# A change to a kernel

A Trainium2 kernel in raw Bass. Each change is traced through the code before it is run; then its result is given, and at the end why.

## The inputs

From the reference program:

~~~python
D_MODEL = 1024
BATCH = 1
SEQ = 256
DEPTH = 2
GRID_W = 64
CTX_LEN = 256
D_MIX = 1024
HEAD_DIM = 64
EPS = 1e-6
A_GROUPS = 4
A_WIDTH = A_GROUPS * HEAD_DIM
CHUNK = 128
B_HEADS = 8
B_KV_HEADS = 2
B_GROUP = B_HEADS // B_KV_HEADS
B_WIDTH = B_HEADS * HEAD_DIM
B_KV_WIDTH = B_KV_HEADS * HEAD_DIM
Q_BLOCK = 128
ATTN_SCALE = HEAD_DIM ** -0.5
ROPE_THETA = 10000.0
HALF_ROT = HEAD_DIM // 2
ROPE_FREQS = HALF_ROT // 2
C_HEADS = 4
C_WIDTH = C_HEADS * HEAD_DIM
M_CHUNK = 128
F_BIAS_LO = 3.0
F_BIAS_HI = 6.0
SPLIT_SIZES = (A_WIDTH, A_WIDTH, A_WIDTH,
               B_WIDTH, B_KV_WIDTH, B_KV_WIDTH, B_WIDTH,
               C_WIDTH, C_WIDTH, C_WIDTH, C_WIDTH, C_WIDTH, 4 * C_HEADS)
D_IN = 3 * A_WIDTH + 2 * B_WIDTH + 2 * B_KV_WIDTH + 5 * C_WIDTH + 4 * C_HEADS
N_MIXERS = 4
N_HEADS = D_MODEL // HEAD_DIM
RMS_EPS = 1e-6
NEG_INF = -1e30
ATTN_QBLOCK = 128
MOBA_BLOCK = 256
MOBA_TOPK = 3
MOBA_QCHUNK = 32
MLA_HEADS = N_HEADS
MLA_Q_LORA = 3 * D_MODEL // 8
def setup_inputs(seed=0):
    out = dict(first_inputs(seed))
    for name, value in second_inputs(seed + 1).items():
        if name != "x":
            out[name + "_2"] = value
    return out
def setup_inputs(seed=0):
    import zlib
    import numpy as np
    out = dict(_drawn_inputs(seed))
    spreads = {}
    factors = {'b_ada': 4.994,
     'g_norm': 6.622,
     'b_s': 8.0,
     'g_q': 8.0,
     'g_k': 8.0,
     'g_head': 8.0,
     'norm_mix_2': 5.507,
     'norm_final_2': 2.846,
     'b_q_norm_2': 8.0,
     'b_kv_norm_2': 8.0,
     'ffn_conv_b_2': 3.706}
    for name, (base, spread) in spreads.items():
        noise = np.random.default_rng([zlib.crc32(name.encode()), seed]).standard_normal(out[name].shape)
        drawn = base * np.exp(spread * noise) if base else spread * noise
        out[name] = jnp.asarray(drawn.astype(out[name].dtype))
    for name, factor in factors.items():
        out[name] = (out[name] * factor).astype(out[name].dtype)
    return out
~~~

## The kernel

This version passes the check below. Parts that the changes do not touch are left out, as marked.

~~~python
from contextlib import ExitStack
import numpy as np
import concourse.bass as bass
from concourse import mybir
F32 = mybir.dt.float32
F32R = mybir.dt.float32r
ALU = mybir.AluOpType
ACT = mybir.ActivationFunctionType
AXX = mybir.AxisListType.X
P = 128
D = 1024
KD = D // P
# ... lines 13 to 28 left out
    at = 0
# ... lines 30 to 38 left out
    at = 0
# ... lines 40 to 94 left out
class Signals:
# ... lines 96 to 98 left out
        self.seen, self.alias = {}, {}
    def sem(self, kind):
        if kind not in self.sems:
            self.sems[kind] = self.ctx.enter_context(self.nc.semaphore(kind))
            self.value[kind] = 0
        return self.sems[kind]
    def raises(self, key, by=1):
        sem = self.sem(key[0])
        self.value[key[0]] += by
        assert key not in self.reached, key
        self.reached[key] = self.value[key[0]]
        return sem, by
    def when(self, key):
        return self.sem(key[0]), 1 if self.known is None else self.known[key]
    def due(self, eng, *keys):
        points = []
        for key in keys:
            while not isinstance(key, list) and key in self.alias:
                key = self.alias[key]
            if isinstance(key, list):
                points += self.due(eng, *key)
            elif key is not None:
                sem, value = self.when(key)
                who = (str(eng.engine), key[0])
                if self.seen.get(who, 0) < value:
                    self.seen[who] = value
                    points.append((sem, value))
        return points
class Use:
    def __init__(self, mem, name, n, fill, free, before):
        self.mem, self.empty = mem, before
        self.full = (f"{name}_filled_by_{fill}", n)
        self.read = {who: (f"{name}_read_by_{who}", n) for who in free}
        self.freed = list(self.read.values())
class Buffer:
    def __init__(self, name, mem):
        self.name, self.mem, self.n, self.before = name, mem, 0, []
# ... lines 136 to 138 left out
        self.before = u.freed
# ... lines 140 to 154 left out
def program(nc, known, stream, vecs, con, x_in, gate_w, gate_b, b_s, w_s, out):
    with ExitStack() as ctx:
        sg = Signals(nc, ctx, known)
        raises, when, due, alias = sg.raises, sg.when, sg.due, sg.alias
        kdup_read, gm_mixed = [None], {}
        def sb(name, shape, dt=F32):
            return ctx.enter_context(nc.sbuf_tensor(name, shape, dt))
# ... lines 162 to 187 left out
        STAT = sb("STAT", [P, 8, 2, 4])
# ... lines 189 to 204 left out
        def con_(name):
            return C[:, CON[name][0]:CON[name][1]]
# ... lines 207 to 293 left out
        def tick(who):
            return raises((f"{who}_step", sg.value.get(f"{who}_step", 0) + 1))
        def ticked(who):
            return sg.sem(f"{who}_step"), sg.value[f"{who}_step"]
# ... lines 298 to 302 left out
        def setup():
            s = stage("setup")
            def dve(e):
# ... lines 306 to 309 left out
                nc.vector.memset(MPREV[:], 0.0).then_inc(*tick("dve"))
                e.wait_ge(*ticked("dve"))
                e.wait_ge(*when(("small_loaded", "all")))
                for l in range(2):
                    g = vec("g_qk", 2 * l)
                    nc.vector.tensor_scalar(g, g, HD ** -0.5, None, ALU.mult).then_inc(*tick("dve"))
                    e.wait_ge(*ticked("dve"))
# ... lines 317 to 323 left out
        def modulation(l, part, cs, room):
# ... lines 325 to 349 left out
            def dve(e):
# ... lines 351 to 357 left out
                nc.vector.tensor_tensor(MOD[:, l, KD * part:KD * (part + 1)],
                                        u.mem[:, 0:2 * KD].rearrange("p (j v) -> p j v", v=2), bias,
                                        ALU.add).then_inc(*raises(u.read["dve"]))
                if part == 1:
                    for point in due(e, u.freed):
                        e.wait_ge(*point)
                    for v in range(2):
                        nc.vector.scalar_tensor_tensor(GAIN[:, l, v, :], MOD[:, l, KD:2 * KD, v], 1.0,
                                                       vec("g_norm", KD * l, KD), ALU.add,
                                                       ALU.mult).then_inc(*raises(("gain_made", l, v)))
# ... lines 368 to 372 left out
        def norm(name, src, nk, n, width, ready, gain, shift=None, dst=0, op_free=None, in_place=False,
# ... lines 374 to 383 left out
            parts = [(v, slice(256 * v, 256 * (v + 1))) for v in range(nv)]
# ... lines 385 to 429 left out
            def dve(e):
# ... lines 431 to 434 left out
                for k in range(nk + 2):
# ... lines 436 to 442 left out
                    for v, q in parts:
# ... lines 444 to 446 left out
                        last = v == nv - 1
                        if in_place:
                            ins.then_inc(*raises(ri.read["dve"] if (last and k == nk - 1) else ("normed", name, k, v)))
# ... lines 450 to 480 left out
        def product(name, jobs, op_block, bank=None):
# ... lines 482 to 490 left out
            def fill_bank(e, j):
# ... lines 492 to 502 left out
                if j.turn is not None:
                    t, rows, width = j.turn
# ... lines 505 to 510 left out
            def empty_bank(e, who, j):
# ... lines 512 to 515 left out
                for c, *_ in j.parts:
# ... lines 517 to 543 left out
        def fm_jobs(c, n, who, evict, first_token=0):
# ... lines 545 to 550 left out
        def tm_parts(c, lo, n, tts, at=0):
# ... lines 552 to 557 left out
        def copy_out(who, ins_out, ins_in, func=ACT.Copy, scale=1.0):
# ... lines 559 to 561 left out
        def projections(l, op_block):
# ... lines 563 to 585 left out
            gates = Job([], "dve",
                        lambda e, u: nc.vector.tensor_tensor(
                            GATE[:], u.mem[:, 0:64].rearrange("p (t n) -> p t n", n=16),
                            GB[:, l, :].unsqueeze(1).broadcast_to([P, TT, 16]), ALU.add).then_inc(*raises(u.read["dve"])),
# ... lines 590 to 621 left out
        def qk_heads(l, pr):
# ... lines 623 to 654 left out
            def pe(e):
                for i in range(nb + 1):
                    if i < nb:
# ... lines 658 to 660 left out
                        nc.tensor.matmul(tot[i].mem[:, 0:m], con_("blk"), sq[i].mem[:, 0:m], start=True,
                                              stop=True).then_inc(*raises(tot[i].full))
                    if i == 1:
# ... lines 664 to 666 left out
                        for kv in range(2):
# ... lines 668 to 670 left out
                            nc.tensor.matmul(rot[0][2 * kv].mem[:], con_("dup")[:, half], kn, start=True,
# ... lines 672 to 674 left out
                            nc.tensor.matmul(rot[0][2 * kv + 1].mem[:, 0:SEQ], con_("duprot")[:, half],
                                                  kn[:, 0:SEQ], start=True, stop=True).then_inc(*raises(rot[0][2 * kv + 1].full))
                    elif i > 1:
# ... lines 678 to 680 left out
                        nc.tensor.matmul(r.mem[:, 0:SEQ], con_("rot16"), proj(blocks[i - 1][0])[:, 0, 0:SEQ],
                                              start=True, stop=True).then_inc(*raises(r.full))
            def dve(e):
                for i in range(nb + 1):
                    if i < nb:
# ... lines 686 to 689 left out
                        nc.vector.scalar_tensor_tensor(x, x, g, ri[i].mem[:, 0:m], ALU.mult, ALU.mult).then_inc(*raises(ri[i].read["dve"]))
                    if i == 1:
                        for kv in range(2):
# ... lines 693 to 695 left out
                            nc.vector.tensor_tensor(t.mem[:, 0:SEQ], turned.mem[:, 0:SEQ], con_("sin1"),
                                                         ALU.mult).then_inc(*raises(turned.read["dve"]))
# ... lines 698 to 702 left out
                            nc.vector.tensor_tensor(KDUP[:, kv, 0:SEQ], plain.mem[:, 0:SEQ], con_("cos1"),
                                                         ALU.mult).then_inc(*raises(plain.read["dve"]))
                            for point in due(e, plain.freed, turned.freed):
                                e.wait_ge(*point)
                            nc.vector.tensor_tensor(KDUP[:, kv, 0:SEQ], KDUP[:, kv, 0:SEQ], t.mem[:, 0:SEQ],
                                                         ALU.add).then_inc(*raises(t.read["dve"]))
                    elif i > 1:
# ... lines 710 to 713 left out
                        nc.vector.tensor_tensor(t.mem[:, 0:SEQ], r.mem[:, 0:SEQ], con_("sin1"), ALU.mult).then_inc(*raises(r.read["dve"]))
                        nc.vector.tensor_tensor(x, x, con_("cos1"), ALU.mult).then_inc(*raises(("q_times_cos", l, i)))
                        e.wait_ge(*when(("q_times_cos", l, i)))
                        nc.vector.tensor_tensor(x, x, t.mem[:, 0:SEQ], ALU.add).then_inc(*raises(t.read["dve"]))
# ... lines 718 to 723 left out
        class Unit:
            def __init__(self, h, parts, v, causal):
                self.h, self.parts, self.v, self.causal = h, parts, v, causal
                self.width = sum(p[3] for p in parts) * P
        def attention(name, units, evict_out, ready, readers, scores_bank=None, turned_bank=None):
            alone = scores_bank is None
            s = stage(name) if alone else Piece()
            nu = len(units)
            S, E, TB, PT, O = [], [], [], [], []
            def take_step(i):
# ... lines 734 to 745 stand in the diff
                    s.scored = S[-1].full
                    s.outs = [o.freed for o in O]
            rows = [slice(64 * (u.h % 2), 64 * (u.h % 2) + 64) for u in units]
            def offsets(u):
                at = 0
                for p in u.parts:
                    yield at, p
                    at += p[3] * P
            def scores(e, i):
                u = units[i]
                for point in due(e, ready(u.h), S[i].empty):
                    e.wait_ge(*point)
                n = len(u.parts)
                for j, (at, (q, keys, _, nkb, _)) in enumerate(offsets(u)):
                    mm = nc.tensor.matmul(S[i].mem[:, at:at + nkb * P], q, keys, start=True, stop=True)
                mm.then_inc(*raises(S[i].full))
            def turn(e, i):
                for point in due(e, ("p_normed", name, i), TB[i].empty):
                    e.wait_ge(*point)
                n = units[i].width // P
                for b in range(n):
                    mm = nc.tensor.transpose(TB[i].mem[:, b * P:(b + 1) * P], E[i].mem[:, b * P:(b + 1) * P], ident)
                mm.then_inc(*raises(TB[i].full))
            def weigh(e, i):
                u, o = units[i], O[i // 2]
                for point in due(e, PT[i].full, o.empty):
                    e.wait_ge(*point)
                for at, (_, _, kb, nkb, col) in offsets(u):
                    for b in range(nkb):
                        mm = nc.tensor.matmul(o.mem[rows[i], col:col + P], u.v(kb + b, u.h),
                                              PT[i].mem[:, at + b * P:at + (b + 1) * P], start=(b == 0),
                                              stop=(b == nkb - 1), skip_group_check=True)
                mm.then_inc(*raises(PT[i].read["pe"]))
# ... lines 779 to 798 stand in the diff
                for j, (at, p) in enumerate(offsets(u)):
                    nc.vector.tensor_reduce(STAT[:, i % 8, 0, j:j + 1], S[i].mem[:, at:at + p[3] * P], AXX,
                                                 ALU.max, negate=True).then_inc(*raises(("neg_max", name, i, j)))
            def exps(e, i):
                u = units[i]
                np_ = len(u.parts)
                for point in due(e, E[i].empty, ("neg_max", name, i, np_ - 1)):
                    e.wait_ge(*point)
                if i >= 8:
                    e.wait_ge(*when(("p_normed", name, i - 8)))
                for j, (at, p) in enumerate(offsets(u)):
                    ins = nc.scalar.activation(E[i].mem[:, at:at + p[3] * P], S[i].mem[:, at:at + p[3] * P],
# ... lines 811 to 826 stand in the diff
                    e.wait_ge(*point)
                copy_out(who, PT[i].mem[:, 0:w], TB[i].mem[:, 0:w]).then_inc(*raises(PT[i].full))
            def step(e, who, i):
# ... lines 830 to 859 stand in the diff
            ntt = TT if l == 0 else SEQ // P
            nh = ntt // 2
            n = ntt * P
            sq = [tile.take("act", ("dve",)) for _ in range(nh)]
            bank = [ABANK.take("pe", ("dve",)) for _ in range(2)]
            t1 = [tile.take("dve", ("dve",)) for _ in range(2)]
            av = AV[:, 0:ntt]
            mean, var = RS[:, 0, 0:4 * ntt], RS[:, 1, 0:4 * ntt]
            groups = av.rearrange("p t g d -> p (t g) d")
            def dve(e):
                for point in due(e, pr["av"]):
                    e.wait_ge(*point)
                nc.vector.tensor_reduce(mean, groups, AXX, ALU.add).then_inc(*tick("dve"))
                e.wait_ge(*ticked("dve"))
                nc.vector.tensor_scalar(mean, mean, -1.0 / HD, None, ALU.mult).then_inc(*tick("dve"))
                e.wait_ge(*ticked("dve"))
                nc.vector.tensor_tensor(groups, groups, spread(mean, 4 * ntt, HD), ALU.add).then_inc(*raises(("v_centred", l)))
                for i in range(nh):
                    for point in due(e, sq[i].full):
                        e.wait_ge(*point)
                    nc.vector.tensor_reduce(var[:, 8 * i:8 * i + 8],
                                                 sq[i].mem[:].rearrange("p (g d) -> p g d", d=HD), AXX, ALU.add).then_inc(*raises(sq[i].read["dve"]))
                e.wait_ge(*when(("v_rstd", l)))
                nc.vector.tensor_tensor(groups, groups, spread(var, 4 * ntt, HD), ALU.mult).then_inc(*raises(("v_normed", l)))
                for j in range(2):
                    for point in due(e, bank[j].full, t1[j].empty, ("u_gated", l, j)):
                        e.wait_ge(*point)
                    bias = BS[:, l, j, :].unsqueeze(1).broadcast_to([P, ntt, P])
                    nc.vector.tensor_tensor(t1[j].mem[:, 0:n].rearrange("p (t q) -> p t q", q=P),
                                                 bank[j].mem[:, 0:n].rearrange("p (t q) -> p t q", q=P), bias,
                                                 ALU.add).then_inc(*raises(bank[j].read["dve"]))
# ... lines 891 to 893 left out
                    nc.vector.tensor_tensor(y, y, t1[j].mem[:, 0:n], ALU.mult).then_inc(*raises(t1[j].read["dve"]))
# ... lines 895 to 907 left out
            def pool(e):
                for point in due(e, pr["au"], pr["az"]):
                    e.wait_ge(*point)
                for j in range(2):
                    u, z = proj(AU + j)[:, 0, 0:n], proj(AZ + j)[:, 0, 0:n]
                    nc.gpsimd.tensor_tensor(u, u, z, ALU.mult).then_inc(*raises(("u_gated", l, j)))
# ... lines 914 to 929 left out
        ORDER = ((2, 3, 0, 1), (3, 2, 1, 0))
        def mlstm_gates(l, pr):
# ... lines 932 to 946 left out
            def cumulate(e):
                for point in due(e, ("log_forget", l), cb.empty):
                    e.wait_ge(*point)
                for d, tri in ((0, "up01"), (1, "low01")):
                    nc.tensor.matmul(cb.mem[:, 16 * d:16 * d + 16], con_(tri), flat(LF[:, 4, d]), start=True,
# ... lines 952 to 972 left out
            def dve(e):
                for point in due(e, pr["gates"]):
                    e.wait_ge(*point)
                for d in range(2):
                    nc.vector.tensor_copy(LF[:, 3, d], gates[:, d, 1]).then_inc(*tick("dve"))
                    e.wait_ge(*ticked("dve"))
                nc.vector.scalar_tensor_tensor(LF[:, 0], LF[:, 3], -1.0, LF[:, 3], ALU.mult, ALU.min).then_inc(*raises(("forget_abs", l)))
                nc.vector.tensor_scalar(LF[:, 3], LF[:, 3], 0.0, None, ALU.min).then_inc(*tick("dve"))
                e.wait_ge(*ticked("dve"))
# ... lines 982 to 988 left out
                for d in range(2):
                    nc.vector.tensor_tensor(GI[:, d], li[d], CUM[:, 0, d], ALU.subtract).then_inc(*tick("dve"))
                    e.wait_ge(*ticked("dve"))
                nc.vector.tensor_tensor(WEND[:], CUM[:, 1], GI[:], ALU.add).then_inc(*raises(("w_end", l)))
                e.wait_ge(*when(("w_max", l)))
                for i in range(4):
                    for d in range(2):
                        tt = ORDER[d][i]
                        if i > 0:
                            nc.vector.tensor_copy(MPREV[:, d, tt], MNEW[:, d, ORDER[d][i - 1]]).then_inc(*tick("dve"))
                            e.wait_ge(*ticked("dve"))
                        nc.vector.tensor_tensor(MNEW[:, d, tt], CUM[:, 1, d, tt], MPREV[:, d, tt],
                                                               ALU.add).then_inc(*tick("dve"))
                        e.wait_ge(*ticked("dve"))
                        nc.vector.tensor_tensor(MNEW[:, d, tt], MNEW[:, d, tt], WMAX[:, d, tt],
                                                               ALU.max).then_inc(*tick("dve"))
                        e.wait_ge(*ticked("dve"))
                nc.vector.tensor_tensor(DW[:, 0], CUM[:, 1], MPREV[:], ALU.add).then_inc(*tick("dve"))
                e.wait_ge(*ticked("dve"))
                nc.vector.tensor_tensor(DW[:, 0], DW[:, 0], MNEW[:], ALU.subtract).then_inc(*tick("dve"))
                e.wait_ge(*ticked("dve"))
                nc.vector.tensor_tensor(DW[:, 1], WEND[:], MNEW[:], ALU.subtract).then_inc(*raises(("decay_args", l)))
                e.wait_ge(*when(("decays", l)))
                for r in range(2):
                    rows = slice(64 * r, 64 * r + 64)
                    for d in range(2):
                        nc.vector.tensor_copy(DECP[rows, d], DW[rows, 0, d, :, r:4:2]).then_inc(*tick("dve"))
                        e.wait_ge(*ticked("dve"))
            def pool(e):
                e.wait_ge(*when(("w_end", l)))
                nc.gpsimd.partition_all_reduce(WMAX[:].rearrange("p d t h -> p (d t h)"),
                                                    WEND[:].rearrange("p d t h -> p (d t h)"), P,
                                                    bass.bass_isa.ReduceOp.max).then_inc(*raises(("w_max", l)))
# ... lines 1022 to 1024 left out
        def mlstm(l, pr, before_h):
# ... lines 1026 to 1030 left out
            units = [(i, d, ORDER[d][i]) for i in range(4) for d in range(2)]
            seen = set()
            plan = []
            for i, d, tt in units:
# ... lines 1035 to 1038 left out
                if u.emit:
# ... lines 1040 to 1049 left out
                    seen.add(tt)
# ... lines 1051 to 1055 left out
                plan.append(u)
            left = 2
            for u in plan:
# ... lines 1059 to 1066 left out
            def pool(e):
                gates.pool(e)
                for u in plan:
                    if not u.emit:
                        continue
                    for j, src, key in ((0, GI, ("w_end", l)), (1, MT, ("m_t", l, u.d, u.tt))):
                        for point in due(e, key, u.diag[j].empty):
                            e.wait_ge(*point)
                        nc.gpsimd.tensor_tensor(v4(u.diag[j].mem), ident.unsqueeze(1).broadcast_to([P, 4, P]),
                                                     spread(src[:, u.d, u.tt], 4, P), ALU.mult).then_inc(*raises(u.diag[j].full))
# ... lines 1077 to 1169 left out
            def dve(e):
# ... lines 1171 to 1176 left out
                for u in plan:
                    d, tt = u.d, u.tt
                    if u.update:
                        for point in due(e, u.kw.empty, ("decays", l), ("gbank_k", l)):
                            e.wait_ge(*point)
                        nc.vector.tensor_tensor(v4(u.kw.mem, HD), KTM[:, tt], spread(DW[:, 1, d, tt], 4, HD),
                                                     ALU.mult).then_inc(*raises(u.kw.full))
                    if u.emit:
                        own, other = ("low", "up") if d == 0 else ("up", "low")
                        for point in due(e, u.gb.full, u.masked.empty):
                            e.wait_ge(*point)
                        nc.vector.tensor_tensor(v4(u.masked.mem), v4(u.gb.mem),
                                                     con_(own).unsqueeze(1).broadcast_to([P, 4, P]), ALU.add).then_inc(*raises(u.gb.read["dve"]))
# ... lines 1190 to 1196 left out
                        nc.vector.tensor_tensor(IG[:, 0, d, tt], MPREV[:, d, tt], MT[:, d, tt],
                                                               ALU.subtract).then_inc(*tick("dve"))
                        e.wait_ge(*ticked("dve"))
                        nc.vector.tensor_tensor(IG[:, 1, d, tt], CUM[:, 0, d, tt], MT[:, d, tt],
                                                               ALU.add).then_inc(*tick("dve"))
                        e.wait_ge(*ticked("dve"))
                        nc.vector.tensor_scalar(IG[:, 1, d, tt], IG[:, 1, d, tt], -1.0, None, ALU.mult).then_inc(*raises(("ig_args", l, d, tt)))
                    if u.jobs[0]:
                        beside.empty_bank(e, "dve", u.jobs[0])
                    if u.emit:
                        for point in due(e, u.mb.full, u.e.empty):
                            e.wait_ge(*point)
                        nc.vector.tensor_tensor(v4(u.e.mem), con_(other).unsqueeze(1).broadcast_to([P, 4, P]),
                                                     v4(u.mb.mem), ALU.subtract).then_inc(*raises(u.e.full))
                    if u.update:
                        for point in due(e, u.up.full):
                            e.wait_ge(*point)
                        for j in range(2):
                            ins = nc.vector.scalar_tensor_tensor(STATE[:, d, u.i + 1, j, :], STATE[:, d, u.i, j, :],
                                                                 DECP[:, d, tt, j:j + 1],
                                                                 u.up.mem[:, j * 65:(j + 1) * 65], ALU.mult,
                                                                 ALU.add)
# ... lines 1219 to 1221 left out
                    if u.emit:
                        for point in due(e, u.sb.full, ("weights_exp", l, d, tt), u.st.empty):
                            e.wait_ge(*point)
                        nc.vector.scalar_tensor_tensor(u.st.mem[:], u.sb.mem[:], HD ** -0.5, u.e.mem[:],
                                                            ALU.mult, ALU.mult).then_inc(*raises(u.st.full))
                    if u.jobs[1]:
                        beside.empty_bank(e, "dve", u.jobs[1])
                    if u.emit:
                        for point in due(e, ("ig", l, d, tt), u.inter.full, u.x.empty):
                            e.wait_ge(*point)
                        nc.vector.tensor_tensor(v4(u.x.mem, 65), v4(u.inter.mem, 65),
                                                     spread(IG[:, 0, d, tt], 4, 65), ALU.mult).then_inc(*raises(u.inter.read["dve"]))
                        for point in due(e, u.inter.freed, u.intra.full):
                            e.wait_ge(*point)
                        nc.vector.tensor_tensor(v4(u.x.mem, 65), v4(u.x.mem, 65), v4(u.intra.mem, 65),
                                                     ALU.add).then_inc(*raises(u.intra.read["dve"]))
# ... lines 1238 to 1240 left out
                        nc.vector.scalar_tensor_tensor(RD[:, d, tt], den, -1.0, IG[:, 1, d, tt],
                                                                      ALU.mult, ALU.max).then_inc(*tick("dve"))
                        e.wait_ge(*ticked("dve"))
                        nc.vector.tensor_tensor(RD[:, d, tt], RD[:, d, tt], den, ALU.max).then_inc(*tick("dve"))
                        e.wait_ge(*ticked("dve"))
                        nc.vector.reciprocal(RD[:, d, tt], RD[:, d, tt]).then_inc(*tick("dve"))
                        e.wait_ge(*ticked("dve"))
                        x = v4(u.x.mem, 65)[:, :, 0:HD]
                        r = spread(RD[:, d, tt], 4, HD)
                        if u.first:
                            nc.vector.tensor_tensor(H[:, tt], x, r, ALU.mult).then_inc(*raises(u.x.read["dve"]))
                        else:
                            nc.vector.tensor_tensor(x, x, r, ALU.mult).then_inc(*tick("dve"))
                            e.wait_ge(*ticked("dve"))
                            nc.vector.tensor_tensor(H[:, tt], H[:, tt], x, ALU.add).then_inc(*raises(u.x.read["dve"]))
                for j in rest:
                    beside.empty_bank(e, "dve", j)
            for u in plan:
# ... lines 1259 to 1271 left out
            s.kw_last = [u for u in plan if u.update][-1].up.full
            alias[("state_operand", l)] = s.kw_last
            s.ready = [u.x.read["dve"] for u in plan if u.emit and not u.first]
            return s
        def mlstm_out(l, pr, ready):
# ... lines 1277 to 1298 left out
            def dve(e):
                for i in range(nh):
                    for point in due(e, sq[i].full):
                        e.wait_ge(*point)
                    nc.vector.tensor_reduce(r[:, 8 * i:8 * i + 8],
                                                 sq[i].mem[:].rearrange("p (g d) -> p g d", d=HD), AXX, ALU.add).then_inc(*raises(sq[i].read["dve"]))
                e.wait_ge(*when(("h_rstd", l)))
                nc.vector.tensor_tensor(groups, groups, spread(r, 4 * ntt, HD), ALU.mult).then_inc(*raises(("h_normed", l)))
                for j in range(2):
# ... lines 1308 to 1310 left out
                    nc.vector.scalar_tensor_tensor(z, bank[j].mem[:, 0:n], vec("g_head", 2 * l + j), z,
                                                        ALU.mult, ALU.mult).then_inc(*raises(bank[j].read["dve"]))
            def pool(e):
                for point in due(e, pr["cz"], pr["co"]):
                    e.wait_ge(*point)
                for j in range(2):
                    z, o = proj(CZ + j)[:, 0, 0:n], proj(CO + j)[:, 0, 0:n]
                    nc.gpsimd.tensor_tensor(z, z, o, ALU.mult).then_inc(*raises(("c_gates", l, j)))
# ... lines 1319 to 1331 left out
        def w_out_product(l, cs, op_block, gate):
            n = T if l == 0 else SEQ
            jobs = []
            for i, c in enumerate(cs):
                def evict(e, u, t, view, i=i):
# ... lines 1337 to 1340 left out
                    for j, (f, v, m) in enumerate(todo):
                        q = slice(256 * v, 256 * v + 256)
                        x = X[:, f, q]
                        ins = nc.vector.scalar_tensor_tensor(x, m[:, q], MOD[:, l, 2 * KD + f, v:v + 1], x, ALU.mult,
                                                             ALU.add)
# ... lines 1346 to 1348 left out
        def added(name, cs, op_block):
            jobs = []
            for i, c in enumerate(cs):
                def evict(e, u, t, view, i=i):
                    x = X[:, 2 * i:2 * i + 2, 0:SEQ]
                    nc.vector.tensor_tensor(x, view, x, ALU.add).then_inc(*raises(u.read["dve"]))
                jobs += fm_jobs(c, SEQ, "dve", evict, SEQ)
            return product(name, jobs, op_block)
        def causal(name, q, k, v, ready, turned_bank):
            units = []
            for h in range(HEADS):
                parts = [(q(h)[:, 0:P], k(h)[:, 0:P], 0, 1, 0), (q(h)[:, P:SEQ], k(h)[:, 0:SEQ], 0, 2, P)]
                units.append(Unit(h, parts, v, True))
# ... lines 1362 to 1369 left out
            return attention(name, units, evict, ready, ("act", "dve"), SBANK, turned_bank)
        def in_turn(name, plan, first):
            s = stage(name)
            for kind, what, n in plan:
                if kind == "step" and n < what.steps - 1 or kind == "rotate":
                    what.take_step(n)
            def pe(e):
                for kind, what, n in plan:
                    if kind == "job":
                        what.fill_bank(e, what.jobs[n])
                    else:
                        what.pe_step(e, n)
            def act(e):
                nc.scalar.preload_act_table_set(LN_EXP)
                first.split_first(e, "act")
                for kind, what, n in plan:
                    if kind == "job":
                        what.empty_bank(e, "act", what.jobs[n])
                    elif kind == "step":
                        what.step(e, "act", n)
            def dve(e):
                first.split_first(e, "dve")
                for kind, what, n in plan:
                    if kind == "job":
                        what.empty_bank(e, "dve", what.jobs[n])
# ... lines 1395 to 1403 stand in the diff
            jobs = []
            view = PROJ[:, 0:4096].rearrange("p (a b) -> p a b", b=SEQ)
            values = PROJ[:, 4096:6144].rearrange("p (t n) -> p t n", t=2)
            for n, c in enumerate(take(QKV)):
                i = QKV // 3 * (n % 3) + n // 3
                if i < 8:
                    who = "act" if i < 4 else "dve"
                    scale = HD ** -0.5 if i < 4 else 1.0
                    jobs += fm_jobs(c, SEQ, who, lambda e, u, t, v, i=i, who=who, scale=scale: copy_out(who, view[:, 2 * i:2 * i + 2, :], v, scale=scale).then_inc(*raises(u.read[who])))
                else:
# ... lines 1414 to 1423 left out
        def rotate(name, n_groups, group, lhsT, cos, sin, rows, ready):
            s = Piece()
            bank, t = {}, {}
            cs = [x.unsqueeze(1).broadcast_to([x.shape[0], 2, SEQ]) for x in (cos, sin)]
            s.ready = [[(f"{name}_rotated", i)] for i in range(n_groups)]
            def take_step(i):
# ... lines 1430 to 1432 left out
            def pe_step(e, i):
# ... lines 1434 to 1437 left out
            def pool_step(e, i):
                for point in due(e, bank[i].full):
                    e.wait_ge(*point)
                nc.gpsimd.tensor_tensor(group(i), group(i), cs[0],
                                        ALU.mult).then_inc(*raises((f"{name}_times_cos", i)))
            def step(e, who, i):
                for point in due(e, bank[i].full, t[i].empty):
                    e.wait_ge(*point)
                tv = t[i].mem[rows, :].rearrange("p (a b) -> p a b", b=SEQ)
                nc.vector.tensor_tensor(tv, bank[i].mem[rows, :].rearrange("p (a b) -> p a b", b=SEQ), cs[1],
                                        ALU.mult).then_inc(*raises(bank[i].read["dve"]))
                for point in due(e, bank[i].freed, (f"{name}_times_cos", i)):
# ... lines 1450 to 1455 stand in the diff
            order = [(what, c, take(1)[0]) for what, c in ffn_order()]
            first = order[0][2]
            by = {(what, c): ch for what, c, ch in order}
            acc = [b.take("pe", ("dve",)) for b in banks[4:8]]
            pad = [PROJ[:, 8192 + 516 * i:8192 + 516 * (i + 1)].rearrange("p (a b) -> p a b", b=SEQ + 2)
                   for i in range(2)]
            g, up, t1, t2 = [], [], [], []
            for c in range(NF):
                g.append(GBANK.take("pe", ("act",)))
# ... lines 1465 to 1494 left out
            def pe(e):
                for what, c, ch in order:
                    if what == "gate":
                        wide(e, g[c], ch)
                    elif what == "up":
# ... lines 1500 to 1527 left out
            def dve(e):
# ... lines 1529 to 1531 left out
                for c in range(NF):
# ... lines 1533 to 1536 left out
                    for tap in (1, 0):
                        for b in range(2):
                            x = t1[c].mem[:, b * SEQ:(b + 1) * SEQ]
                            ins = nc.vector.scalar_tensor_tensor(x, pad[c % 2][:, b, tap:tap + SEQ],
                                                                 vec("conv_w", 66 * l + 22 * tap + j + b), x,
                                                                 ALU.mult, ALU.add)
# ... lines 1543 to 1551 left out
                    nc.vector.tensor_tensor(t2[c].mem[:], t1[c].mem[:], up[c].mem[:], ALU.mult).then_inc(*raises(t2[c].full))
# ... lines 1553 to 1560 left out
                for i, a in enumerate(acc):
                    x = X[:, 2 * i:2 * i + 2, 0:SEQ]
                    nc.vector.tensor_tensor(x, two(a.mem), x, ALU.add).then_inc(*raises(a.read["dve"]))
# ... lines 1564 to 1587 left out
        def mla_q(op_block):
            jobs, h = [], 0
            for c, nh in zip(take(UQ), UQ_HEADS):
                for a in range(0, nh, 2):
                    two_ = range(a, min(a + 2, nh))
                    parts = [(c, lambda m, j=j: m[0:96, j * SEQ:(j + 1) * SEQ], 3,
                              lambda k, b=b: (cols(c, k, 96 * b, 96, 96 * nh), op(k, 0, SEQ)))
                             for j, b in enumerate(two_)]
                    parts = [(c, p[1], 3, lambda k, b=b, c=c, nh=nh: (cols(c, k, 96 * b, 96, 96 * nh), op(k, 0, SEQ)))
                             for p, b in zip(parts, two_)]
                    m = len(two_)
                    jobs.append(Job(parts, "act", lambda e, u, h=h, m=m: nc.scalar.activation(
# ... lines 1600 to 1605 left out
        def mla_kv(op_block):
            cn, cv = take(UKV)
            jobs = []
            for a in range(0, 8, 2):
                parts = [(cn, lambda m, j=j: m[:, j * SEQ:(j + 1) * SEQ], 2,
# ... lines 1611 to 1616 left out
                jobs.append(Job(parts, "dve", evict))
            for tt in range(2):
                for half in range(2):
                    parts = [(cv, lambda m: m[:], 2, lambda k, tt=tt, half=half: (
                        op(3 + k, tt * P, P), cols(cv, k, 512 * half, 512, 1024)))]
                    jobs.append(Job(parts, "act", lambda e, u, tt=tt, half=half: nc.scalar.activation(
# ... lines 1623 to 1626 left out
        def mla_shared_key(ready):
# ... lines 1628 to 1632 left out
            def pe(e):
                for point in due(e, ready, bank.empty):
                    e.wait_ge(*point)
                nc.tensor.matmul(bank.mem[r, 0:SEQ], con_("rot16")[r, 64:96], kr, start=True, stop=True,
                                      tile_position=(64, 64)).then_inc(*raises(bank.full))
            def dve(e):
                for point in due(e, bank.full, t.empty):
                    e.wait_ge(*point)
                nc.vector.tensor_tensor(t.mem[r, 0:SEQ], bank.mem[r, 0:SEQ], con_("sinm")[r], ALU.mult).then_inc(*raises(bank.read["dve"]))
                nc.vector.tensor_tensor(kr, kr, con_("cosm")[r], ALU.mult).then_inc(*tick("dve"))
                e.wait_ge(*ticked("dve"))
                nc.vector.tensor_tensor(kr, kr, t.mem[r, 0:SEQ], ALU.add).then_inc(*raises(t.read["dve"]))
            def act(e):
                for point in due(e, t.freed):
                    e.wait_ge(*point)
                nc.scalar.activation(K3[r], kr.unsqueeze(1).broadcast_to([32, HEADS, SEQ]), ACT.Copy).then_inc(*raises(("shared_key_given",)))
# ... lines 1649 to 1656 left out
        for l in range(2):
# ... lines 1658 to 1666 left out
            pr = projections(l, nm.block)
# ... lines 1668 to 1681 left out
            for kind in (("lat", "ctx") if l == 0 else ("lat",)):
                kb0, nkb, q0 = (0, 4, 0) if kind == "lat" else (2, 2, SEQ)
                units, where = [], []
                for pair in range(4):
                    for qt in range(2):
                        where.append((pair, q0 + qt * P))
                        for h in (2 * pair, 2 * pair + 1):
                            qs = slice(q0 + qt * P, q0 + qt * P + P)
                            units.append(Unit(h, [(q_tile(h)[:, qs], k_rows(h)[:, kb0 * P:(kb0 + nkb) * P], kb0,
                                                   nkb, 0)], v_b, False))
                def evict(e, who, o, j, where=where):
                    if who == "dve":
                        pair, c0 = where[j]
                        z = proj(BZ + pair)[:, 0, c0:c0 + P]
                        nc.vector.tensor_tensor(z, o.mem[:, 0:P], z, ALU.mult).then_inc(*raises(o.read["dve"]))
                at = attention(f"attn{l}{kind}", units, evict,
# ... lines 1698 to 1700 left out
                if l == 0 and kind == "lat":
# ... lines 1702 to 1712 left out
            wo = w_out_product(l, wo_chunks, sp.block, gate_made[l])
# ... lines 1714 to 1721 left out
        nm = plain_norm("norm_mix0", "norm_mix", 0, nf.ready, op_free)
        qkv = moba_qkv(nm.block)
        rt = rotate("moba_rotate", 8, lambda i: qkv.qk[:, 2 * i:2 * i + 2, :], con_("rot32"), con_("cos2"),
                    con_("sin2"), slice(0, P), lambda i: qkv.pair[i])
        rows = lambda h: slice(64 * (h % 2), 64 * (h % 2) + 64)
        at = causal("moba", lambda h: qkv.qk[rows(h), h // 2, :], lambda h: qkv.qk[rows(h), 8 + h // 2, :],
                    lambda b, h: qkv.v[:, b, h * HD:(h + 1) * HD],
                    lambda h: [rt.ready[h // 4], rt.ready[4 + h // 4], qkv.v_ready[h // 4]],
                    lambda i: RBANK if i < HEADS else PBANK)
# ... lines 1731 to 1739 stand in the diff
        nm = plain_norm("norm_ffn0", "norm_ffn", 0, wo.done, wo.used)
        ff = ffn(0, nm.block)
        nm = plain_norm("norm_mix1", "norm_mix", KD, ff.done, ff.used)
        la = mla_latent(nm.block)
        nkv = norm("kv_norm", lambda k: lat(3 + k), 2, SEQ, KV_LORA, la.done, lambda v, k: vec("kv_norm", k),
                   dst=3, op_free=la.used)
        nq = norm("q_norm", lambda k: lat(k), 3, SEQ, Q_LORA, la.done, lambda v, k: vec("q_norm", k),
                  op_free=la.used)
        mla_shared_key(la.done)
        mkv = mla_kv(lambda k: nkv.block(k - 3))
        mq = mla_q(nq.block)
        r = slice(64, 96)
        heads_of = [range(a, min(a + 2, top)) for top, low in ((7, 0), (14, 7), (16, 14)) for a in range(low, top, 2)]
        jobs_of = [[j for j, hs in enumerate(heads_of) if 2 * i in hs or 2 * i + 1 in hs] for i in range(8)]
        rq = rotate("mla_rotate", 8, lambda i: Q3[r, 2 * i:2 * i + 2, :], con_("rot16")[r, 64:96],
                    con_("cosm")[r], con_("sinm")[r], r, lambda i: [mq.jobs[j].u.freed for j in jobs_of[i]])
        at = causal("mla", lambda h: Q3[:, h, :], lambda h: K3[:, h, :],
                    lambda b, h: V3[:, b, h * HD:(h + 1) * HD],
                    lambda h: [rq.ready[h // 2], mkv.done, ("shared_key_given",)],
                    lambda i: RBANK if i < HEADS - 4 else PBANK)
        n_kv = len(mkv.jobs)
        plan = [("job", mkv, j) for j in range(n_kv)] + [("job", mq, 0), ("job", mq, 1), ("rotate", rq, 0)]
        given = 2
        for i in range(1, 8):
            plan.append(("step", at, 2 * i - 2))
            while given < len(mq.jobs) and given <= max(jobs_of[min(i + 1, 7)]):
                plan.append(("job", mq, given))
                given += 1
            plan += [("rotate", rq, i), ("step", at, 2 * i - 1)]
        plan += [("step", at, i) for i in range(14, at.steps)]
        in_turn("mla", plan, mkv)
        wo = added("mla_out", take(WO_B), at.block)
        nm = plain_norm("norm_ffn1", "norm_ffn", KD, wo.done, wo.used)
        ff = ffn(1, nm.block)
        last = plain_norm("last_norm", "norm_final", 0, ff.done, None, in_place=True)
        assert len(chunks) == N_CHUNKS, len(chunks)
        block = ctx.enter_context(nc.Block())
        @block.sync
        def _(sp):
# ... lines 1779 to 1783 left out
            for c in chunks:
                if c.before is not None:
                    for point in due(sp, c.before.lo if c.before.split else c.before.used):
# ... lines 1787 to 1794 left out
            for point in due(sp, last.ready):
# ... lines 1796 to 1798 left out
        @block.tensor
# ... lines 1800 to 1803 left out
        @block.scalar
# ... lines 1805 to 1808 left out
        @block.vector
# ... lines 1810 to 1813 left out
        @block.gpsimd
# ... lines 1815 to 1823 left out
def _program_into(nc, known):
    args = [nc.dram_tensor(f"in_{n}", s, F32, kind="ExternalInput").ap() for n, s in _SHAPES.items()]
    out = nc.dram_tensor("out_0", (P, KD, SEQ), F32, kind="ExternalOutput").ap()
    return program(nc, known, *args, out)
def lay_out(i):
# ... lines 1829 to 1845 left out
    qkv = a["a_w_qkv_2"][0]
    n = QKV // 3
    s += [blocks(qkv, 256)[[n * part + g for g in range(n) for part in range(3)]], blocks(a["a_w_o_2"][0], 256)]
    def ffn_chunks(l):
        part = {"gate": blocks(a["ffn_w_gate_2"][l], 256), "up": blocks(a["ffn_w_up_2"][l], 256),
                "down": a["ffn_w_down_2"][l].reshape(NF, 2, P, D).transpose(0, 2, 1, 3).reshape(NF, P, -1)}
        return np.stack([part[what][c] for what, c in ffn_order()])
# ... lines 1853 to 1859 left out
    uq, at = a["b_w_uq_2"][0], 0
# ... lines 1861 to 1875 left out
    return {
# ... lines 1877 to 1881 left out
        "gate_b": np.broadcast_to(a["b_gates"][None], (P, 2, 16)),
        "b_s": np.broadcast_to(b_s, (2, 2, 2, HD, P)).reshape(2, 2, P, P).transpose(2, 0, 1, 3),
# ... lines 1884 to 1894 left out
~~~

## The check

Each version is built for the chip and then run in the instruction-level simulator with its race detector on. The run must end, and the outputs must be finite and agree with the reference within bounds. A version can fail by a data race, a semaphore race, a deadlock, NaN or inf, wrong values, a read of memory that it has not written, or a refusal by the build. The simulator fills memory that was never written with NaN and refuses most reads of bytes that still belong to an earlier tile.

## Change 1, to the kernel above

~~~diff
--- before.py
+++ after.py
@@ -734,12 +734,12 @@
                 if i < nu:
                     S.append((scores_bank or ABANK).take("pe", ("act",)))
                     E.append(tile.take("act", ("pe",)))
-                if 2 <= i < nu + 2:
+                if 3 <= i < nu + 3:
                     TB.append((TBANK if alone else turned_bank(i)).take("pe", ("act" if i % 2 else "dve",)))
                     PT.append(tile.take("act" if i % 2 else "dve", ("pe",)))
-                if i >= 3 and (i - 3) % 2 == 0:
+                if i >= 4 and i % 2 == 0:
                     O.append(OBANK.take("pe", readers))
-                if i == nu + 2:
+                if i == nu + 3:
                     for j in range(nu):
                         TB[j].freed[:] = [PT[j].full]
                         E[j].freed[:] = [TB[j].full]
@@ -779,20 +779,19 @@
             def pe_step(e, i):
                 if i < nu:
                     scores(e, i)
-                if 2 <= i < nu + 2:
-                    turn(e, i - 2)
                 if 3 <= i < nu + 3:
-                    weigh(e, i - 3)
+                    turn(e, i - 3)
+                if 4 <= i < nu + 4:
+                    weigh(e, i - 4)
             def maxima(e, i):
                 u = units[i]
                 for point in due(e, S[i].full):
                     e.wait_ge(*point)
                 if u.causal:
-                    last = [at + (p[3] - 1) * P for at, p in offsets(u)]
-                    for at in last:
-                        nc.vector.tensor_tensor(S[i].mem[:, at:at + P], S[i].mem[:, at:at + P],
-                                                               con_("low"), ALU.add).then_inc(*tick("dve"))
-                        e.wait_ge(*ticked("dve"))
+                    own = S[i].mem[:, 0:4 * P].rearrange("p (a b) -> p a b", b=2 * P)[:, :, 0:P]
+                    nc.vector.tensor_tensor(own, own, con_("low").unsqueeze(1).broadcast_to([P, 2, P]),
+                                            ALU.add).then_inc(*tick("dve"))
+                    e.wait_ge(*ticked("dve"))
                 if i >= 8:
                     for point in due(e, S[i - 8].freed):
                         e.wait_ge(*point)
@@ -811,16 +810,22 @@
                                                ACT.Exp, bias=STAT[:, i % 8, 0, j:j + 1],
                                                accum_out=STAT[:, i % 8, 1, j:j + 1])
                     ins.then_inc(*raises(S[i].read["act"] if j == np_ - 1 else ("exp_part", name, i, j)))
-            def normalise(e, i):
+            def invert(e, i):
                 u = units[i]
                 np_ = len(u.parts)
                 for point in due(e, S[i].read["act"]):
                     e.wait_ge(*point)
-                nc.vector.reciprocal(STAT[:, i % 8, 1, 0:np_], STAT[:, i % 8, 1, 0:np_]).then_inc(*tick("dve"))
-                e.wait_ge(*ticked("dve"))
+                nc.vector.reciprocal(STAT[:, i % 8, 1, 0:np_],
+                                     STAT[:, i % 8, 1, 0:np_]).then_inc(*raises(("sum_inverted", name, i)))
+            def pool_step(e, i):
+                u = units[i]
+                for point in due(e, ("sum_inverted", name, i)):
+                    e.wait_ge(*point)
                 for j, (at, p) in enumerate(offsets(u)):
                     x = E[i].mem[:, at:at + p[3] * P]
-                    nc.vector.tensor_scalar(x, x, STAT[:, i % 8, 1, j:j + 1], None, ALU.mult).then_inc(*raises(("p_normed", name, i) if j == np_ - 1 else ("p_part_normed", name, i, j)))
+                    r = STAT[:, i % 8, 1, j:j + 1].broadcast_to([P, p[3] * P])
+                    nc.gpsimd.tensor_tensor(x, x, r, ALU.mult).then_inc(
+                        *raises(("p_normed", name, i) if j == len(u.parts) - 1 else ("p_part_normed", name, i, j)))
             def take_turned(e, who, i):
                 w = units[i].width
                 for point in due(e, TB[i].full, PT[i].empty):
@@ -830,30 +835,34 @@
                 if i < nu:
                     (maxima if who == "dve" else exps)(e, i)
                 if who == "dve" and 1 <= i < nu + 1:
-                    normalise(e, i - 1)
-                if 2 <= i < nu + 2 and (i % 2 == 1) == (who == "act"):
-                    take_turned(e, who, i - 2)
-                if i >= 4 and (i - 4) % 2 == 1:
-                    j = (i - 4) // 2
+                    invert(e, i - 1)
+                if 3 <= i < nu + 3 and (i % 2 == 1) == (who == "act"):
+                    take_turned(e, who, i - 3)
+                if i >= 5 and i % 2 == 0:
+                    j = (i - 5) // 2
                     for point in due(e, PT[2 * j + 1].read["pe"]):
                         e.wait_ge(*point)
                     evict_out(e, who, O[j], j)
             def pe(e):
-                for i in range(nu + 3):
+                for i in range(nu + 4):
                     pe_step(e, i)
             def act(e):
                 nc.scalar.preload_act_table_set(LN_EXP)
-                for i in range(nu + 4):
+                for i in range(nu + 5):
                     step(e, "act", i)
             def dve(e):
+                for i in range(nu + 5):
+                    step(e, "dve", i)
+            def pool(e):
+                for i in range(nu):
+                    pool_step(e, i)
+            s.take_step, s.pe_step, s.step, s.pool_step, s.steps, s.units = take_step, pe_step, step, pool_step, nu + 5, nu
+            s.block = lambda k: O[k].freed
+            s.pool_done = lambda i: ("p_normed", name, i)
+            if alone:
                 for i in range(nu + 4):
-                    step(e, "dve", i)
-            s.take_step, s.pe_step, s.step, s.steps = take_step, pe_step, step, nu + 4
-            s.block = lambda k: O[k].freed
-            if alone:
-                for i in range(nu + 3):
                     take_step(i)
-                s.pe, s.act, s.dve = pe, act, dve
+                s.pe, s.act, s.dve, s.pool = pe, act, dve, pool
             return s
         def gmlp(l, pr, ws_key):
             s = stage(f"gmlp{l}")
@@ -1395,9 +1404,19 @@
                     else:
                         what.step(e, "dve", n)
             def pool(e):
+                before, before_key = None, None
                 for kind, what, n in plan:
-                    if kind == "rotate":
-                        what.pool_step(e, n)
+                    if kind == "step":
+                        n -= 1
+                        if not 0 <= n < what.units:
+                            continue
+                    elif kind == "job":
+                        continue
+                    if before not in (None, what):
+                        for point in due(e, before_key):
+                            e.wait_ge(*point)
+                    what.pool_step(e, n)
+                    before, before_key = what, what.pool_done(n)
             s.pe, s.act, s.dve, s.pool = pe, act, dve, pool
             return s
         def moba_qkv(op_block):
@@ -1450,6 +1469,7 @@
                     e.wait_ge(*point)
                 nc.vector.tensor_tensor(group(i), group(i), tv, ALU.add).then_inc(*raises(t[i].read["dve"]))
             s.take_step, s.pe_step, s.pool_step, s.step = take_step, pe_step, pool_step, step
+            s.pool_done = lambda i: (f"{name}_times_cos", i)
             return s
         def ffn(l, op_block):
             s = stage(f"ffn{l}")
@@ -1731,9 +1751,9 @@
         plan = [("job", qkv, 0), ("job", qkv, 1), ("rotate", rt, 0), ("job", qkv, 2), ("rotate", rt, 4)]
         for g in range(1, 4):
             i, j = 4 * g - 4, 3 * g
-            plan += [("step", at, i), ("job", qkv, j), ("step", at, i + 1), ("job", qkv, j + 1),
-                     ("step", at, i + 2), ("rotate", rt, g), ("job", qkv, j + 2), ("step", at, i + 3),
-                     ("rotate", rt, 4 + g)]
+            plan += [("job", qkv, j), ("step", at, i), ("job", qkv, j + 1), ("step", at, i + 1),
+                     ("rotate", rt, g), ("job", qkv, j + 2), ("rotate", rt, 4 + g), ("step", at, i + 2),
+                     ("step", at, i + 3)]
         plan += [("step", at, i) for i in range(12, at.steps)]
         in_turn("moba", plan, qkv)
         wo = added("moba_out", take(WO_A), at.block)
~~~

### Trace

1. The diff in order:
 - `take_step`: TB and PT are taken at steps 3..nu+2, O at even steps from 4, and the `freed` rewrite moves to nu+3.
 - `pe_step`: `turn` lags by 3 and `weigh` by 4.
 - `maxima`: two mask adds become one strided add on `S[i].mem`.
 - `normalise` splits into DVE `invert` (semaphore `sum_inverted`) and GpSimd `pool_step` (E in place, STAT read, `p_normed`).
 - `step`: `take_turned` lags by 3, eviction moves to even steps, and the loops grow to nu+4 and nu+5.
 - `in_turn`'s `pool` serves steps and rotates, and `rotate` gains `pool_done`.
 - The moba plan is reordered.

2. Index ranges, nu = 16 (4 pairs × 2 × 2 units, or 16 heads).
 - TB and PT: steps 3..18 give 16 uses. Step 3 takes TB[0] and runs `turn(e, 0)`; step 10 handles unit 7; step 18 handles unit 15.
 - O: `i >= 4 and i % 2 == 0` with takes up to 19 gives 4, 6, ..., 18, which is 8 uses. `weigh` at step 4 uses O[0], at step 5 O[0], at step 6 O[1], at step 19 O[7].
 - Eviction: step 6 gives (6-5)//2 = 0, step 12 gives 3, step 20 gives 7, and `steps` is 21.
 - Step 6 waits for `PT[1].read["pe"]`, raised at PE step 5.
 - All counts match.

3. Does `in_turn` reach the `freed` rewrite? `n < what.steps - 1` admits 0..19, and 19 is nu+3. The alone form loops `range(nu + 4)`, also ending at 19. The lists are altered in place before any engine body is emitted, so `TB` and `E` dependents see them. TB's reader is "act" at odd i, and `take_turned` at step i uses the same parity, so `copy_out(who...)` fills PT under the name it was taken with.

4. Mask. For a causal unit, offsets are 0 (one block) and 128 (two blocks). The old adds were at 0 and 128+128 = 256. The new view takes 512 columns as a=2, b=256, first 128 of each: columns 0..127 and 256..383. These are the same columns, inside the 384 written by `scores`. Is an unwritten column touched? No, 384..511 falls outside the slice. The operand has one PSUM input and one SBUF input on the Vector engine, which is legal, and fp32 output to PSUM is legal. The tick is waited on before `tensor_reduce`.

5. New GpSimd operands. E is an SBUF tile, and `r` is `STAT[:, i % 8, 1, j:j + 1]` broadcast over 128, 256 or 512 columns in SBUF. The Trainium skill's PSUM page forbids GpSimd any PSUM operand; none is present, since S is left to ACT and DVE. The engine reads E and STAT bytes written by ACT and DVE.
 - Who fills them first? `exps` writes E and accumulates the sum, raising `S[i].read["act"]` on the last part. DVE waits on that, runs the reciprocal and raises `sum_inverted`, and GpSimd waits on that.
 - The two-part case signals part 0 separately, but ACT is strict FIFO, so the last part covers it.

6. Can `turn` start after only part 1 is scaled? `p_normed` sits on the last GpSimd multiply. The skill's GPSIMD page says consecutive Pool instructions are not a barrier between cores, yet each core finishes its share of N before N+1, and completion needs all eight cores. So completion of the last part covers part 0. The parts touch disjoint E columns and neither reads what the other wrote.

7. STAT reuse. Slot i%8, half 1, is rewritten by `exps(i)` after `p_normed` of i-8; the wait remains and now names the GpSimd increment. In the next attention, i < 8 has no such wait. Is it open? Slot 7 was last read by GpSimd for unit 15. DVE's `take_turned(15)` at step 18 waits TB[15].full, and PE raised that after waiting `p_normed` 15. The next `maxima(0)` on DVE follows, and ACT's `exps(0)` waits its `neg_max`. The chain covers every slot.

8. E reuse. The next owner waits for `TB[j].full`, which follows `p_normed`, so GpSimd's write is covered. PE's `turn` also waits `p_normed` directly.

9. Does the longer lag close a cycle over tiles? The number of tiles is in left-out lines. In steady state a step takes E[i] and PT[i-3]. `exps(i)` can wait safely on the turn of unit i-3, done at PE step i. Two rotates before step i+2 in the moba plan add two takes: back from E[i+2] stand t, t, PT, E[i+1], PT, E[i]. Six tiles reach unit E[i], a distance of two. That distance, or a smaller ring, cannot be settled from the printed lines.

10. O ring. Even with one bank, `weigh` for O[j] at step 2j+4 waits for DVE or ACT eviction at step 2j+4, which needs PT[2j-1] read at PE step 2j+3 and the turn issued earlier in PE step 2j+4. It terminates.

11. GpSimd order in `in_turn`. Step n handles unit n-1: step 0 is skipped, step 1 does 0, step 16 does 15, step 17 is skipped. It waits on DVE's `invert(n-1)` in step n, and PE needs `p_normed` of n-3 at step n, served at plan step n-2. DVE's rotate waits `_times_cos`; GpSimd first completes earlier plan steps, all behind DVE work already issued. No cycle. The switch wait on `before_key` names an increment already queued. `units`, `pool_done` and `pool_step` exist on both pieces.

12. Moba plan. g = 1: job 3, step 0, job 4, step 1, rotate 1, job 5, rotate 5, step 2, step 3. Rotate 1 needs q chunk job 3 and rotate 5 needs k chunk job 4; both stand earlier. Heads 4..7 start at step 4, after both rotates. g = 3 gives job 9, step 8, job 10, step 9, rotate 3, job 11, rotate 7, steps 10 and 11, then step 12. The values for head 12 are weighed at step 16, long after job 11. RBANK takes follow plan order and every engine follows it, so bank waits point backwards. PBANK turns start at step 16, or at 12 for mla, where the last query jobs are given at i = 6, before step 12.

13. `p_normed` now rises only on GpSimd and `sum_inverted` only on DVE, so each has one incrementing queue. In the alone stages, `s.pool` joins the other stages' pool bodies; the collecting line is left out.

14. Weighing: no fault stands. The riskiest new access is the in-place GpSimd scaling of E between ACT's write and PE's transpose; it is closed by the `sum_inverted` wait and by `("p_normed", name, i)` in `turn`. The remaining doubt is a tile ring too short for the longer lag. The forecast is that the version passes.

Verdict before the run: it passes the check (chance of passing: 85 in 100).

### Result

The version passed the check.

## Why change 1 passed

A near version failed with a data race:

~~~text
RaceCondition: Serialization hazard (Pool instruction with Q7 core 4 reading SBUF partitions 64-79 then Pool instruction with Q7 core 0 reading SBUF partitions 64-79): the earlier instruction is Pool instruction #136 and engine Pool is only synchronized with Pool instructions through #132 when the current instruction issues; two Q7 cores both reading, or both writing, the same 16 SBUF partitions at the same time can corrupt data and hang the Pool engine (seen on trn2 hardware). Make the Pool engine wait for the earlier instruction's completion before it issues the current one.
Earlier instruction:
[cut]
~~~

From that version to this one:

~~~diff
--- before.py
+++ after.py
@@ -859,4 +859,5 @@
             s.take_step, s.pe_step, s.step, s.pool_step, s.steps, s.units = take_step, pe_step, step, pool_step, nu + 5, nu
             s.block = lambda k: O[k].freed
+            s.pool_done = lambda i: ("p_normed", name, i)
             if alone:
                 for i in range(nu + 4):
@@ -1404,9 +1405,17 @@
                         what.step(e, "dve", n)
             def pool(e):
+                before, before_key = None, None
                 for kind, what, n in plan:
-                    if kind == "rotate":
-                        what.pool_step(e, n)
-                    elif kind == "step" and 1 <= n <= what.units:
-                        what.pool_step(e, n - 1)
+                    if kind == "step":
+                        n -= 1
+                        if not 0 <= n < what.units:
+                            continue
+                    elif kind == "job":
+                        continue
+                    if before not in (None, what):
+                        for point in due(e, before_key):
+                            e.wait_ge(*point)
+                    what.pool_step(e, n)
+                    before, before_key = what, what.pool_done(n)
             s.pe, s.act, s.dve, s.pool = pe, act, dve, pool
             return s
@@ -1461,4 +1470,5 @@
                 nc.vector.tensor_tensor(group(i), group(i), tv, ALU.add).then_inc(*raises(t[i].read["dve"]))
             s.take_step, s.pe_step, s.pool_step, s.step = take_step, pe_step, pool_step, step
+            s.pool_done = lambda i: (f"{name}_times_cos", i)
             return s
         def ffn(l, op_block):
~~~

The risk is in the mla stage, where GpSimd now alternates between two partition layouts. `x = E[i].mem[:, at:at + p[3] * P]` starts at partition 0, so core 4 serves partitions 64-79. The rotation's operand `Q3[r, 2 * i:2 * i + 2, :]` with `r = slice(64, 96)` starts at 64, so core 0 serves them. Completing one Pool instruction does not hold back the next (the Trainium skill's GPSIMD page). The rule against two cores on the same partitions comes from the message.

`if before not in (None, what):` followed by `due(e, before_key)` makes GpSimd wait for the last instruction of the other piece at each switch. The near version differs only in lacking this wait and its `pool_done` keys. Its message names core 4, then core 0, on 64-79: likely an attention scaling followed by a rotation, since no pair is printed. Four instructions separate #132 from #136, which fits two units of two parts. The opposite switch was already ordered: `invert` follows the rotation on DVE, which waits for `_times_cos`.

In moba both operands span all 128 partitions, so the cores agree. The kernel before the change ran only rotations on GpSimd in these stages.

The trace in hindsight. The forecast was right, but the trace never closed the decisive risk. Step 11 came nearest, treating the switch wait only as free of deadlock: "The switch wait on `before_key` names an increment already queued". Step 6 considered cores only between two parts of one unit, whose operands both start at partition 0, and step 14 ranked the E hand-off as riskiest. No mention was made of `slice(64, 96)` changing the core map. One clause of step 11 is false: "`units`, `pool_done` and `pool_step` exist on both pieces". `rotate` sets `pool_step` and `pool_done` but no `units`. This does no harm, because `what.units` is read only under `kind == "step"`, where the piece is the attention. Step 9 rested on a left-out tile count and step 13 on a left-out collecting line; the pass settles both in the simulator. Chip behaviour: not run.

To carry over. When GpSimd work with one start partition is interleaved with work at another, map each operand's partitions to cores from its own start, and check for a completion wait on GpSimd, direct or through another engine, at every switch where they overlap.
